# A change to a kernel

A Trainium2 kernel in raw Bass. Each change is traced through the code before it is run; then its result is given, and at the end why.

## The inputs

From the reference program:

~~~python
D_MODEL = 1024
BATCH = 1
SEQ = 512
DEPTH = 1
GLA_HEADS = 4
GLA_DK = 128
GLA_DV = 256
GLA_GATE_RANK = 16
GLA_GATE_NORM = 16.0
GLA_CHUNK = 64
SWA_HEADS = 16
SWA_KV_HEADS = 4
SWA_HEAD_DIM = 64
SWA_WINDOW = 128
SWA_BLOCK = 128
ROPE_THETA = 500000.0
ROPE_DIM = SWA_HEAD_DIM // 4
PEER_HEADS = 8
PEER_NKEYS = 128
PEER_EXPERTS = PEER_NKEYS * PEER_NKEYS
PEER_QDIM = 256
PEER_TOPK = 16
PEER_TOKEN_BLOCK = 128
NORM_EPS = 1e-6
GLA_KW = GLA_HEADS * GLA_DK
GLA_VW = GLA_HEADS * GLA_DV
SWA_QW = SWA_HEADS * SWA_HEAD_DIM
SWA_KVW = SWA_KV_HEADS * SWA_HEAD_DIM
IN_SPLITS = (GLA_KW, GLA_KW, GLA_VW, GLA_VW, GLA_GATE_RANK, SWA_QW, SWA_KVW, SWA_KVW, D_MODEL, D_MODEL)
IN_WIDTH = sum(IN_SPLITS)
IN_SPLIT_POINTS = tuple(int(v) for v in np.cumsum(IN_SPLITS)[:-1])
N_HEADS_A = 8
HEAD_DIM_A = 64
ROPE_DIM_A = HEAD_DIM_A // 4
NOPE_DIM_A = HEAD_DIM_A - ROPE_DIM_A
KV_RANK = 128
IDX_HEADS = 8
IDX_DIM = 32
IDX_ROPE_DIM = IDX_DIM // 4
TOPK_MAX = 256
N_HEADS_B = 8
def setup_inputs(seed=0):
    out = dict(first_inputs(seed))
    for name, value in second_inputs(seed + 1).items():
        if name != "x":
            out[name + "_2"] = value
    return out
def setup_inputs(seed=0):
    import zlib
    import numpy as np
    out = dict(_drawn_inputs(seed))
    spreads = {}
    factors = {'norm_mix_g': 3.385,
     'b_gk': 3.519,
     'gla_norm_g': 6.246,
     'q_norm_g': 8.0,
     'k_norm_g': 8.0,
     'attn_sinks': 64.0,
     'norm_ffn_g': 8.0,
     'w_peer_q': 3.375,
     'peer_sub_keys': 3.372,
     'peer_u': 3.667,
     'peer_v': 3.343,
     'g_mix_2': 3.458,
     'g_kv_2': 28.946,
     'g_out_a_2': 64.0,
     'g_out_b_2': 64.0,
     'g_ffn_2': 37.198}
    for name, (base, spread) in spreads.items():
        noise = np.random.default_rng([zlib.crc32(name.encode()), seed]).standard_normal(out[name].shape)
        drawn = base * np.exp(spread * noise) if base else spread * noise
        out[name] = jnp.asarray(drawn.astype(out[name].dtype))
    for name, factor in factors.items():
        out[name] = (out[name] * factor).astype(out[name].dtype)
    return out
~~~

## The kernel

This version passes the check below. Parts that the changes do not touch are left out, as marked.

~~~python
from contextlib import ExitStack
import numpy as np
import concourse.bass as bass
from concourse import mybir
F32 = mybir.dt.float32
F32R = mybir.dt.float32r
F16 = mybir.dt.float16
I32 = mybir.dt.int32
U32 = mybir.dt.uint32
ALU = mybir.AluOpType
ACT = mybir.ActivationFunctionType
AX = mybir.AxisListType
T, D = 512, 1024
NB = T // 128
NC = D // 128
EPS = 1e-6
NEG = -1e30
GONE = -3e38
THETA = 500000.0
MAGIC = 12582912.0
# ... lines 21 to 26 stand in the diff
    cols, at = [], {}
    def add(name, a):
        a = np.asarray(a, np.float32).reshape(128, -1)
        at[name] = (sum(c.shape[1] for c in cols), a.shape[1])
# ... lines 31 to 53 left out
class Steps:
    def __init__(self, sem, points):
        self.sem, self.points, self.n = sem, points, 0
    def up(self, *names, by=1):
        self.n += by
        for name in names:
            self.points[name] = (self.sem, self.n)
        return by
    def now(self):
        return self.sem, self.n
class Waits:
    def __init__(self, engine):
        self.engine, self.seen = engine, {}
    def wait_ge(self, sem, value):
        if value > self.seen.get(id(sem), 0):
            self.engine.wait_ge(sem, value)
            self.seen[id(sem)] = value
# ... lines 71 to 75 left out
def build(nc, inp, out, at, gbuf, hbuf, xbuf, mod_d):
    with ExitStack() as ctx:
        ncst = sum(n for _, n in at.values())
        cst = ctx.enter_context(nc.sbuf_tensor("cst", [128, ncst], F32))
        Xt = ctx.enter_context(nc.sbuf_tensor("xres", [128, NB * D], F32))
        Hh = ctx.enter_context(nc.sbuf_tensor("ht_hi", [128, NC * T], F32R))
        Hl = ctx.enter_context(nc.sbuf_tensor("ht_lo", [128, NC * T], F32R))
# ... lines 83 to 88 left out
        PSt = ctx.enter_context(nc.psum_tensor("ps", [128, 8 * 512], F32))
        points = {}
        all_steps = {}
        def steps(name):
            if name not in all_steps:
                all_steps[name] = Steps(ctx.enter_context(nc.semaphore(name)), points)
            return all_steps[name]
        def at_point(*name):
            return points[name] if counted else points.get(name, (None, 0))
        counted = False
        P, A, V, G = steps("pe_done"), steps("act_done"), steps("dve_done"), steps("pool_done")
        dm_x = [steps(f"x_landed{b}") for b in range(NB)]
        dm_cst = steps("constants_landed")
        dm_slot = [steps(f"unit_landed{i}") for i in range(R)]
        dm_h = [steps(f"h_kept{i}") for i in range(2)]
        dm_g = [steps(f"g_stored{i}") for i in range(2)]
        dm_gl = [steps(f"g_landed{i}") for i in range(3)]
        dm_hl = [steps(f"h_landed{i}") for i in range(2)]
# ... lines 107 to 112 stand in the diff
            o, n = at[name]
            return cst[:, o:o + n]
        def at_(o, n):
            assert o + n <= SCR
            return scr[:, o:o + n]
# ... lines 118 to 122 left out
        def row(name):
            return inp[name] if len(inp[name].shape) == 1 else inp[name].rearrange("o d -> (o d)")
        X = Xt[:, :].rearrange("p (b d) -> p b d", b=NB)
        HTh = Hh[:, :].rearrange("p (c t) -> p c t", c=NC)
        HTl = Hl[:, :].rearrange("p (c t) -> p c t", c=NC)
        ident = c("ident")
        one = c("one")
        bank_of, user, held, turn = {}, {}, set(), [0]
        def psum(key):
            b = bank_of.get(key, 0)
            return PSt[:, b * 512:(b + 1) * 512]
# ... lines 134 to 144 left out
        units, number = [], {}
# ... lines 146 to 188 left out
        before = dict(zip(split_units[2:], split_units))
# ... lines 190 to 222 left out
        def matmuls(e, ps, pairs, *names):
            n = len(pairs)
            for i, (l, r) in enumerate(pairs):
                ins = e.matmul(ps, l, r, start=(i == 0), stop=(i == n - 1))
            if names:
                ins.then_inc(P.sem, P.up(*names))
        def three(lh, ll, rh, rl):
            return [(lh, rh), (lh, rl), (ll, rh)]
# ... lines 231 to 235 left out
        def rows_major(e, w, key, wv, n, blk, *names):
            ps = bank(w, key)
            tk = slice(blk * 128, (blk + 1) * 128)
            matmuls(e, ps[:, 0:n], [x for cc in range(NC) for x in three(
                HTh[:, cc, tk], HTl[:, cc, tk], wv[0][:, cc, 0:n], wv[1][:, cc, 0:n])], ("ps", key), *names)
        def transposes(e, w, key, srcs, *names):
            ps = bank(w, key)
            for j, src in enumerate(srcs):
                ins = e.transpose(ps[:, j * 128:(j + 1) * 128], src, ident)
            ins.then_inc(P.sem, P.up(("ps", key), *names))
        def put_act(e, w, key, dst, src, *names, func=ACT.Copy):
            w.wait_ge(*at_point("ps", key))
            e.activation(dst, src, func).then_inc(A.sem, A.up(("free", key), *names))
# ... lines 249 to 268 left out
            e.reciprocal(ss, ss).then_inc(V.sem, V.up(("rstd", tag)))
        def root_act(e, w, tag, ss):
# ... lines 271 to 277 stand in the diff
                self.sq = at_(o + 4 + 2 * D, D)
            def pe(self, e, w):
                for b in range(NB):
                    w.wait_ge(*at_point("row", self.tag, b))
                    h = self.hb[b % 2]
# ... lines 283 to 299 left out
            def dve_root(self, e, w):
                w.wait_ge(*at_point("squares", self.tag))
                mean_dve(e, w, self.tag, self.ss, D)
            def dve(self, e, w):
                w.wait_ge(*at_point(*self.ready))
                w.wait_ge(*at_point("rstd", self.tag))
# ... lines 306 to 311 stand in the diff
                    if self.shift is not None:
                        ins.then_inc(V.sem, V.up())
                        w.wait_ge(*V.now())
                        ins = e.tensor_tensor(h, h, self.shift, ALU.add)
                    ins.then_inc(V.sem, V.up(("row", self.tag, b)))
# ... lines 317 to 319 left out
            def low(self, e, w, b):
                for j0 in (0, 4):
                    k = (self.tag, b, j0)
                    tk = slice(b * 128, (b + 1) * 128)
# ... lines 324 to 329 left out
        def sp_row(e, name, dst, src):
            s = steps(name)
            e.dma_start(dst, src.partition_broadcast(128)).then_inc(s.sem, s.up((name,), by=16))
# ... lines 333 to 368 left out
        def gla_pe(e, w):
# ... lines 370 to 403 left out
            for blk in range(NB):
                ps = bank(w, ("att", blk))
                for h in range(4):
                    names = [("ps", ("att", blk))] if h == 3 else []
                    tk = slice(blk * 128, (blk + 1) * 128)
# ... lines 409 to 426 left out
                                     P.sem, P.up(("ps", ("o", blk, h))))
# ... lines 428 to 430 left out
                                     P.sem, P.up(("ps", ("s", blk, half, h)), ("scan_pe",)))
# ... lines 432 to 681 left out
                    ins.then_inc(P.sem, P.up(("ps", ("pv", n, g)), ("pv_pe", n)))
# ... lines 683 to 948 left out
        def mod_pool(e, w, n):
# ... lines 950 to 964 left out
            e.tensor_tensor(sums[k], tm[:, 0, :], tm[:, 1, :], ALU.add).then_inc(G.sem, G.up(("mod_summed", n)))
        def modulated_sp(e, w, tag, part, o, o_tmp, g_name):
# ... lines 967 to 969 left out
            e.dma_start(at_(o, 2 * D), mod_d[3072 * part:3072 * part + 2 * D].partition_broadcast(128)).then_inc(
                s.sem, s.up(by=16))
            e.dma_start(at_(o_tmp, D), row(g_name).partition_broadcast(128)).then_inc(s.sem, s.up(("mod_in", tag), by=16))
        def modulated_dve(e, w, tag, o, o_tmp):
            gs = at_(o + D, D)
            w.wait_ge(*at_point("mod_in", tag))
            e.scalar_tensor_tensor(out=gs, in0=gs, scalar=1.0, in1=at_(o_tmp, D), op0=ALU.add, op1=ALU.mult).then_inc(
# ... lines 977 to 1003 stand in the diff
        order = list(peer_order())
        late = {u for kind, u, j, x in order if kind == "up" and j == 0 and x}
        class Peer:
            def __init__(self, tag, nq, norm, gate):
                self.tag, self.nq, self.norm, self.gate = tag, nq, norm, gate
                self.QP = at_(0 if nq == 16 else 12288, nq * 512).rearrange("p (b j t) -> p b j t", b=NB, j=nq)
                self.SCS = [at_(2048 * r, 2048) for r in range(NB)]
                o = 8192
                self.S2 = at_(o + 2048, 2048).rearrange("p (g n) -> p g n", g=16)
                self.CA = at_(o + 4096, 2048).rearrange("p (h a b) -> p h a b", h=8, a=16)
                self.EQ = at_(o + 6144, 2048).rearrange("p (h a b) -> p h a b", h=8, a=16)
                self.C2 = self.S2.rearrange("p g n -> p (g n)").rearrange("p (h n) -> p h n", h=8)
                self.CAf = self.CA.rearrange("p h a b -> p h (a b)")
                o += 8192
                self.T16 = at_(o, 256).rearrange("p (g k) -> p g k", g=16)
                self.I16 = at_(o + 256, 256).bitcast(U32).rearrange("p (g k) -> p g k", g=16)
                self.F16 = at_(o + 512, 256)
                self.BV = at_(o + 768, 128).rearrange("p (h k) -> p h k", h=8)
                self.BP = at_(o + 896, 128).bitcast(U32).rearrange("p (h k) -> p h k", h=8)
                self.HL = [at_(o + 1024 + 128 * r, 128) for r in range(2)]
                self.HF = [at_(o + 1280 + 128 * r, 128) for r in range(2)]
                self.IX = [at_(o + 1536 + 128 * r, 128) for r in range(2)]
# ... lines 1026 to 1050 stand in the diff
                    w.wait_ge(*self.pt("keys_zero"))
                    s = steps("keys2_landed")
                    for r in range(2):
                        e.dma_start(self.kd[64 * r:64 * r + 64, 128 * r:128 * r + 128], inp[f"peer_keys{r + 1}_2"]).then_inc(
                            s.sem, s.up((tag, "keys"), by=16))
                for kind, a, b, _ in order:
                    if kind == "up":
# ... lines 1058 to 1063 left out
                        if b == 1 and self.nq == 16 and a <= 48:
                            mod_sp(e, w, a)
                    if kind == "spread" and a >= 4 and a % 4 < 2:
# ... lines 1067 to 1075 stand in the diff
                        self.fetch(e, w, (u + 1) // 2 + 1)
                    if u == 0:
                        self.fetch(e, w, 1)
                    load(e, w, U[tag + "v", u] + R + 1)
# ... lines 1080 to 1095 stand in the diff
                gs = slice(8 * m, 8 * m + 8)
                s = dm_g[u % 2]
                w.wait_ge(*self.pt("spread", 4 * u + 3))
                e.dma_start(gbuf[gs, :, u, :].rearrange("g p n -> p g n"),
                            self.GS[u % 2].rearrange("p (g j) t -> p g (j t)", j=4)[:, gs, :]).then_inc(
# ... lines 1101 to 1109 stand in the diff
                if g >= 3:
                    w.wait_ge(*self.pt("g_used", g - 3))
                s = dm_gl[g % 3]
                e.dma_start(self.GB[g % 3].rearrange("p b j t -> p (b j t)"), gbuf[g].rearrange("p b n -> p (b n)")).then_inc(
                    s.sem, s.up((self.tag, "g_landed", g), by=16))
                if g >= 2:
                    w.wait_ge(*self.pt("weighed", 2 * g - 3))
                for u in (2 * g, 2 * g + 1):
                    w.wait_ge(*self.pt("kept", u))
                s = dm_hl[g % 2]
                e.dma_start(self.HB[g % 2].rearrange("p j t -> p (j t)"), hbuf[g]).then_inc(
                    s.sem, s.up((self.tag, "h_landed", g), by=16))
            def pe(self, e, w):
                tag, nq = self.tag, self.nq
# ... lines 1124 to 1139 left out
                for tb in range(NB):
                    for q in range(4):
                        ps = bank(w, (tag, "sc", tb, q))
                        for m in range(n):
# ... lines 1144 to 1146 left out
                            if nq == 16 and (tb, j) == (NB - 1, nq - 1):
                                names.append(("slot", mk))
                            matmuls(e, ps[:, m * wd:(m + 1) * wd], [(self.QP[:, tb, j, :], kv)], *names)
                for kind, a, b, _ in order:
                    if kind == "up":
# ... lines 1152 to 1160 stand in the diff
                m = U[self.tag + "u", u]
                w.wait_ge(*at_point("lo", m))
# ... lines 1163 to 1176 stand in the diff
                    ps = bank(w, key)
                    for t in range(4):
                        names = [("ps", key)] if t == 3 else []
                        matmuls(e, ps[:, t * 128:(t + 1) * 128],
                                [(OH[:, g, 0, t, :], GO[:, g, x, t, :]) for x in range(2)], *names)
            def down_pe(self, e, w):
                tag = self.tag
                for u in range(NU):
                    m = U[tag + "v", u]
                    w.wait_ge(*self.pt("weighed", u))
# ... lines 1187 to 1198 stand in the diff
                                ins = e.matmul(PSt[:, b * 512:(b + 1) * 512], l, r, start=(u == 0 and k == 0),
                                               stop=(u == NU - 1 and k == 5), skip_group_check=True)
                            if u == NU - 1:
                                ins.then_inc(P.sem, P.up(("ps", (tag, "y", b)), ("used", m)))
                            elif b == 7:
                                ins.then_inc(P.sem, P.up(("used", m), (tag, "down", u)))
            def act(self, e, w):
                tag, nq = self.tag, self.nq
# ... lines 1207 to 1220 left out
                for kind, a, b, _ in order:
                    if kind == "up":
                        self.up_act(e, w, a, b)
                        if b == 1 and nq == 16 and a <= 48:
                            mod_act(e, w, a)
                    if kind == "pick" and b == 15:
# ... lines 1227 to 1235 stand in the diff
                            e.activation(self.RT[:, gs, r, :, :], bc(src, [128, 32, 4, 2]), ACT.Copy).then_inc(
                                A.sem, A.up((tag, "routes", a)))
# ... lines 1238 to 1252 stand in the diff
                for g in range(2):
                    key = (self.tag, "sp", i, g)
                    t0 = 8 * (i % 4) + 4 * g
                    w.wait_ge(*at_point("ps", key))
                    if u >= 2:
                        w.wait_ge(*self.pt("g", u - 2))
                    e.activation(self.GS[u % 2][:, :, t0:t0 + 4].rearrange("p i t -> p t i"),
                                 psum(key).rearrange("p (t i) -> p t i", t=4), ACT.Copy, scale=1.0 / GATE).then_inc(
                                     A.sem, A.up(("free", key), (self.tag, "spread", i)))
# ... lines 1262 to 1274 left out
            def dve(self, e, w):
                tag, nq = self.tag, self.nq
# ... lines 1277 to 1284 left out
                for kind, a, b, _ in order:
                    if kind == "up":
                        if b == (1 if a in late else 0):
                            split_lo(e, w, U[tag + "u", a] + 1)
                        if b == 1 and nq == 16 and a <= 48:
# ... lines 1290 to 1298 stand in the diff
                            e.scalar_tensor_tensor(
# ... lines 1300 to 1306 stand in the diff
                tag = self.tag
                SC = self.SCS[tb].rearrange("p (g n) -> p g n", g=16)
                if i == 0:
                    w.wait_ge(*self.pt("scored", tb))
# ... lines 1311 to 1320 left out
                if i == 11:
# ... lines 1322 to 1324 left out
                    e.tensor_scalar(self.HL[1].bitcast(U32), BPf, 15, None, ALU.bitwise_and).then_inc(V.sem, V.up())
                if i in (11, 13):
# ... lines 1327 to 1329 left out
                    e.tensor_copy(self.HF[r], self.HL[r].bitcast(U32)).then_inc(V.sem, V.up())
# ... lines 1331 to 1333 left out
                if i in (12, 14):
                    r = (i - 11) // 2
                    Fv = self.F16.rearrange("p (h s k) -> p h s k", h=8, s=2)
                    w.wait_ge(*V.now())
# ... lines 1338 to 1344 stand in the diff
                if i == 15:
                    GA = self.GA
                    e.tensor_tensor(GA, self.BV, bc(self.BV[:, :, 0:1], [128, 8, 16]), ALU.subtract).then_inc(
                        V.sem, V.up((tag, "less_max", tb)))
                    w.wait_ge(*self.pt("gate_exp", tb))
                    e.tensor_reduce(self.sm, GA, AX.X, ALU.add).then_inc(V.sem, V.up())
# ... lines 1351 to 1353 left out
                    e.tensor_tensor(GA, GA, bc(self.sm.unsqueeze(2), [128, 8, 16]), ALU.mult).then_inc(
                        V.sem, V.up((tag, "picked", tb)))
            def top16(self, e, w, i, n, src, work, vals, idx):
                w.wait_ge(*V.now())
                for g in range(n):
                    if i == 0:
                        ins = e.max(vals[:, g, 0:8], src[:, g, :])
                    if i == 1:
                        ins = e.max_index(idx[:, g, 0:8], vals[:, g, 0:8], src[:, g, :])
                    if i == 2:
                        ins = e.match_replace(work[:, g, :], vals[:, g, 0:8], src[:, g, :], GONE)
                    if i == 3:
                        ins = e.max(vals[:, g, 8:16], work[:, g, :])
# ... lines 1367 to 1376 stand in the diff
                e.tensor_tensor(OH.rearrange(pairs, d=2),
                                bc(self.iota16.rearrange("p (i d) -> p i d", d=2).unsqueeze(1), [128, 16, 64, 2]),
                                bc(self.RT[:, gs, :, :, :].rearrange("p g r t d -> p (g r t) d").unsqueeze(2), [128, 16, 64, 2]),
                                ALU.is_equal).then_inc(V.sem, V.up())
                w.wait_ge(*V.now())
                for g in range(2):
                    names = [(self.tag, "one_hot", i)] if g else []
                    oh = OH[:, g, 1:2, :, :].rearrange("p x t (i d) -> p x t i d", d=2)
                    e.tensor_tensor(GO[:, g, :, :, :].rearrange("p x t (i d) -> p x t i d", d=2), bc(oh, [128, 2, 4, 64, 2]),
                                    bc(self.RG[:, 2 * i + g, :, :, :].unsqueeze(3), [128, 2, 4, 64, 2]), ALU.mult).then_inc(
                                        V.sem, V.up(*names))
            def down_dve(self, e, w):
                tag = self.tag
                for u in range(NU + 1):
                    if u < NU:
# ... lines 1392 to 1402 stand in the diff
                    if self.gate is None:
                        e.tensor_tensor(xv, xv, psum((tag, "y", b)), ALU.add).then_inc(
                            V.sem, V.up(("free", (tag, "y", b)), (tag, "x", blk)))
                    else:
                        y = at_(1024 + 512 * b, 512)
                        e.tensor_tensor(y, psum((tag, "y", b)), self.gate_in[:, s * 512:(s + 1) * 512], ALU.mult).then_inc(
                            V.sem, V.up(("free", (tag, "y", b)), (tag, "yg", b)))
            def weigh_dve(self, e, w, u):
                g = u // 2
                w.wait_ge(*self.pt("g_landed", g))
                w.wait_ge(*self.pt("h_landed", g))
# ... lines 1414 to 1420 stand in the diff
                    e.tensor_tensor(self.Wp[u % 4][:, 1, j, :], hv, self.Wp[u % 4][:, 0, j, :].bitcast(F32),
                                    ALU.subtract).then_inc(V.sem, V.up((self.tag, "weighed", u)))
            def pool(self, e, w):
                tag = self.tag
# ... lines 1425 to 1441 stand in the diff
            for b in range(NB):
                w.wait_ge(*at_point("p1", "x", b))
                e.dma_start(xbuf[b], X[:, b, :]).then_inc(dm_xs[b].sem, dm_xs[b].up(("x_stored", b), by=16))
# ... lines 1445 to 1462 left out
        LF = at_(6784, 512).rearrange("p (b n) -> p b n", b=NB)
# ... lines 1464 to 1521 left out
        def mixers_pe(e, w):
# ... lines 1523 to 1557 left out
            for sb in range(NB):
                ins = e.matmul(ps[:, sb * 128:512], LF[:, sb, :], c("uo")[:, 0:512 - sb * 128],
                               start=(sb == 0), stop=(sb == NB - 1), skip_group_check=True)
            ins.then_inc(P.sem, P.up(("ps", "cum")))
# ... lines 1562 to 1625 left out
        def mixers_act(e, w):
# ... lines 1627 to 1693 left out
            for i in range(COUNT + 3):
# ... lines 1695 to 1708 left out
                if i < COUNT:
# ... lines 1710 to 1712 left out
                    for hh in range(4):
                        ins = e.activation(SS[:, hh, :], SS[:, hh, :], ACT.Exp, bias=nrow[r][:, hh:hh + 1],
                                           accum_out=den[r][:, hh:hh + 1])
# ... lines 1716 to 1845 left out
                    e.tensor_scalar(AM[n], SCW[:, 0:L], -2e38, NEG, ALU.is_gt, ALU.mult).then_inc(V.sem, V.up(("chosen",)))
# ... lines 1847 to 1900 left out
        def mixed_act(e, w):
            w.wait_ge(*at_point("mix_out"))
            for blk in range(NB):
                for s in range(2):
                    if blk or s:
                        w.wait_ge(*A.now())
                    e.activation(TB[:, 0, :], MIX[:, blk, 512 * s:512 * s + 512], ACT.Square,
                                 accum_out=ssm[:, 2 * blk + s:2 * blk + s + 1]).then_inc(A.sem, A.up(("squares", "mix")))
# ... lines 1909 to 1915 left out
        def mixed_dve(e, w):
# ... lines 1917 to 1931 left out
            for s in range(4):
                split_lo(e, w, U["wo2", s] + 1)
                for blk in range(NB):
# ... lines 1935 to 1942 left out
                    xv = X[:, blk, s * 256:(s + 1) * 256]
                    e.tensor_tensor(xv, xv, y, ALU.add).then_inc(V.sem, V.up(("mixed", blk)))
        def mixed_low(e, w, blk):
            for j0 in (0, 4):
                k = ("mt", blk, j0)
# ... lines 1948 to 1961 stand in the diff
            w.wait_ge(*at_point("squares", "out"))
            mean_dve(e, w, "out", ssf, D)
            w.wait_ge(*V.now())
            w.wait_ge(*at_point("final_gain"))
# ... lines 1966 to 1968 left out
        def final_sp(e, w):
            for b in range(NB):
                w.wait_ge(*at_point("out", b))
                e.dma_start(out[0, b * 128:(b + 1) * 128, :], X[:, b, :]).then_inc(
                    dm_out[b].sem, dm_out[b].up(("out_stored", b), by=16))
# ... lines 1974 to 2048 left out
        turn[0] = 0
# ... lines 2050 to 2066 left out
def _arrays(inputs):
    a = {k: np.asarray(v) for k, v in inputs.items()}
    table, at = const_table()
    def up_rows(u):
        u = u.reshape(128, 64, 2, NC, 128)
        return np.ascontiguousarray(u.transpose(1, 4, 3, 2, 0)).reshape(64, 128, UNIT)
    sent = {"cst": table}
    for k in NAMES:
        sent[k] = a[k]
# ... lines 2076 to 2081 stand in the diff
    sent["w_uk_2"] = np.ascontiguousarray(a["w_uk_2"][0].transpose(1, 2, 0))
# ... lines 2083 to 2088 stand in the diff
         "c_2", "positions_2", "w_ada_2", "b_ada_2", "g_mix_2", "w_in_2", "g_kv_2", "w_uk_2", "w_uv_2", "b_forget_2",
         "g_out_a_2", "g_out_b_2", "w_out_2", "g_ffn_2", "w_peer_q_2", "peer_keys1_2", "peer_keys2_2", "peer_u_2",
         "peer_v_2", "g_final_2"]
def make(nc, sent, at):
# ... lines 2093 to 2100 stand in the diff
def kernel(**inputs):
    import concourse.bacc as _bacc
    from concourse.bass_utils import run_bass_kernel_spmd as _run
    sent, at = _arrays(inputs)
# ... lines 2105 to 2108 left out
~~~

## The check

Each version is built for the chip and then run in the instruction-level simulator with its race detector on. The run must end, and the outputs must be finite and agree with the reference within bounds. A version can fail by a data race, a semaphore race, a deadlock, NaN or inf, wrong values, a read of memory that it has not written, or a refusal by the build. The simulator fills memory that was never written with NaN and refuses most reads of bytes that still belong to an earlier tile.

## Change 1, to the kernel above

~~~diff
--- before.py
+++ after.py
@@ -21,6 +21,7 @@
 TWO_PI = 6.283185307179586
 R = 2
 UNIT = 2048
+ND = T - 128
 GATE = 2.0 ** 15
 def const_table():
     p = np.arange(128)
@@ -107,6 +108,7 @@
         dm_mw = [steps(f"ada_landed{i}") for i in range(2)]
         dm_mb = [steps(f"ada_bias_landed{i}") for i in range(4)]
         dm_md = [steps(f"mod_stored{i}") for i in range(2)]
+        dm_rows = [steps(f"rows_landed{i}") for i in range(5)]
         dm_xs = [steps(f"x_stored{b}") for b in range(NB)]
         dm_out = [steps(f"out_stored{b}") for b in range(NB)]
         def c(name):
@@ -271,7 +273,8 @@
             w.wait_ge(*at_point("mean", tag))
             e.activation(ss, ss, ACT.Sqrt).then_inc(A.sem, A.up(("root", tag)))
         class Norm:
-            def __init__(self, tag, gain, shift, o, rows, ready):
+            def __init__(self, tag, gain, shift, o, rows, ready, kept=False):
+                self.kept = kept
                 self.tag, self.gain, self.shift, self.rows, self.ready = tag, gain, shift, rows, ready
                 self.ss = at_(o, 4)
                 self.hb = [at_(o + 4, D), at_(o + 4 + D, D)]
@@ -306,6 +309,8 @@
                 for b in range(NB):
                     if b >= 2:
                         w.wait_ge(*at_point("turned", self.tag, b - 2))
+                    if b == 2 and self.kept:
+                        w.wait_ge(*at_point("row_kept", self.tag))
                     h = self.hb[b % 2]
                     ins = e.scalar_tensor_tensor(out=h, in0=X[:, b, :], scalar=self.ss[:, b:b + 1], in1=self.gain,
                                                  op0=ALU.mult, op1=ALU.mult)
@@ -977,27 +982,49 @@
                 V.sem, V.up(("modulated", tag)))
         NU = 64
         LAST = 2 * NU - 6
+        SLOTS = 128
+        STEPS = ND // 8
+        GROUPS = ND // 32
         def peer_order():
-            at_u, owed = 0, 0.0
+            at_u, slot, owed, debt = 0, 0, 0.0, 0.0
+            costs = [3.0] * 5 + [2.5] + [2.7] * 5 + [3.0, 4.4, 3.0, 4.4, 8.0]
+            one_step, one_dot = 2.7, 1.4
+            rest = (NB - 1) * sum(costs) + STEPS * one_step
+            pace = (sum(costs) + rest + SLOTS * one_dot) / LAST
+            each = rest / (SLOTS - 4)
             def due(cost, late):
-                nonlocal at_u, owed
+                nonlocal at_u, slot, owed, debt
                 owed += cost
-                while owed >= 3.45:
-                    owed -= 3.45
-                    if at_u < LAST:
-                        yield "up", at_u // 2, at_u % 2, late
-                        at_u += 1
-            costs = [3.0] * 5 + [2.5] + [2.7] * 5 + [3.0, 4.4, 3.0, 4.4, 8.0]
+                if chosen:
+                    debt += cost
+                while True:
+                    if debt >= each and slot < SLOTS:
+                        debt -= each
+                        yield "dot", slot, 0, 0
+                        slot += 1
+                        owed += one_dot
+                    elif owed >= pace:
+                        owed -= pace
+                        if at_u < LAST:
+                            yield "up", at_u // 2, at_u % 2, late
+                            at_u += 1
+                    else:
+                        break
+            chosen = False
             for tb in range(NB):
                 for i, cost in enumerate(costs):
                     yield "pick", tb, i, 0
                     yield from due(cost, False)
                 yield "turn", tb, 0, 0
-            for i in range(64):
+                chosen = True
+            for i in range(STEPS):
                 yield "spread", i, 0, 0
-                yield from due(3.45, True)
-            yield "spread", 64, 0, 0
-            yield "spread", 65, 0, 0
+                yield from due(one_step, True)
+            yield "spread", STEPS, 0, 0
+            yield "spread", STEPS + 1, 0, 0
+            while slot < SLOTS:
+                yield "dot", slot, 0, 0
+                slot += 1
             while at_u < 2 * NU:
                 yield "up", at_u // 2, at_u % 2, False
                 at_u += 1
@@ -1026,25 +1053,36 @@
                 self.GA = at_(o + 1792, 128).rearrange("p (h k) -> p h k", h=8)
                 self.sm = at_(o + 1920, 8)
                 o += 2048
-                self.RT = at_(o, 1024).bitcast(F16).rearrange("p (g r t d) -> p g r t d", r=2, t=4, d=2)
-                self.RG = at_(o + 1024, 1024).bitcast(F16).rearrange("p (g x t d) -> p g x t d", x=2, t=4, d=2)
+                self.RT = at_(o, 768).bitcast(F16).rearrange("p (g r t d) -> p g r t d", r=2, t=4, d=2)
+                self.RG = at_(o + 768, 768).bitcast(F16).rearrange("p (g x t d) -> p g x t d", x=2, t=4, d=2)
                 self.iota16 = at_(o - 64, 64).bitcast(F16)
-                self.WT = at_(o + 2048, 2048).rearrange("p (r j t) -> p r j t", r=2, j=2)
+                self.WT = at_(o + 1536, 4 * ND).rearrange("p (r j t) -> p r j t", r=2, j=2)
                 self.GS = [at_(4096 * r, 4096).rearrange("p (i t) -> p i t", t=32) for r in range(2)]
-                self.OH = [at_(8192 + 2048 * r, 1024).bitcast(F16).rearrange("p (g r t i) -> p g r t i", g=2, r=2, t=4)
-                           for r in range(4)]
-                self.GO = [at_(9216 + 2048 * r, 1024).bitcast(F16).rearrange("p (g x t i) -> p g x t i", g=2, x=2, t=4)
-                           for r in range(4)]
-                self.GB = [at_(12288 + 2048 * r, 2048).rearrange("p (b j t) -> p b j t", b=16, j=4) for r in range(3)]
-                self.HB = [at_(22528 + 2048 * r, 2048).rearrange("p (j t) -> p j t", j=4) for r in range(2)]
+                self.OH = [at_(10240 + 2048 * r, 1024).bitcast(F16).rearrange("p (g r t i) -> p g r t i", g=2, r=2, t=4)
+                           for r in range(3)]
+                self.GO = [at_(11264 + 2048 * r, 1024).bitcast(F16).rearrange("p (g x t i) -> p g x t i", g=2, x=2, t=4)
+                           for r in range(3)]
+                self.GB = [at_(12288 + 4 * ND * r, 4 * ND).rearrange("p (b j t) -> p b j t", b=GROUPS, j=4) for r in range(3)]
+                self.HB = [at_(22528 + 4 * ND * r, 4 * ND).rearrange("p (j t) -> p j t", j=4) for r in range(2)]
                 Wp = [Hh[:, 2048 * r:2048 * r + 2048] for r in range(2)] + [Hl[:, 2048 * r:2048 * r + 2048] for r in range(2)]
-                self.Wp = [x.rearrange("p (s j t) -> p s j t", s=2, j=2) for x in Wp]
+                self.Wp = [x[:, 0:4 * ND].rearrange("p (s j t) -> p s j t", s=2, j=2) for x in Wp]
                 self.kd = at_(8192, 256)
                 self.gate_in = at_(0, D)
+                self.EID = c("cmask").bitcast(U32)
+                self.W0 = c("u64")
+                self.HD = c("band")[:, 0:128]
+                self.UR = [at_(x, D) for x in (8192, 9216, 21504)]
+                self.VR = [at_(x, D) for x in (8192, 9216, 21504, 10240, 11264)]
+                self.XR = at_(1024, D)
+                self.u_table = inp[tag + "_rows_u"]
+                self.v_table = inp["peer_v" if nq == 16 else "peer_v_2"].rearrange("o e d -> (o e) d")
             def pt(self, *name):
                 return at_point(self.tag, *name)
             def sp(self, e, w):
                 tag = self.tag
+                w.wait_ge(*at_point(*self.norm.rows[0][0]))
+                s = dm_xs[0]
+                e.dma_start(xbuf[0], X[:, 0, :]).then_inc(s.sem, s.up((tag, "x_saved"), by=16))
                 for m in range(U[tag + "q", 0], U[tag + "u", 0]):
                     load(e, w, m + R + 1)
                 if self.nq == 8:
@@ -1067,9 +1105,11 @@
                         self.store(e, w, a // 4 - 1, 2 * (a % 4))
                         self.store(e, w, a // 4 - 1, 2 * (a % 4) + 1)
                 self.keep(e, w, NU - 1)
+                w.wait_ge(*self.pt("dotted", SLOTS - 1))
+                s = dm_x[0]
+                e.dma_start(X[:, 0, :] if self.gate is None else self.XR, xbuf[0]).then_inc(
+                    s.sem, s.up((tag, "x_back"), by=16))
                 if self.gate is not None:
-                    w.wait_ge(*self.pt("g", 14))
-                    w.wait_ge(*self.pt("g", 15))
                     sp_row(e, "gate_row", self.gate_in, self.gate)
                 for u in range(NU):
                     if u % 2 and (u + 1) // 2 + 1 <= NU // 2 - 1:
@@ -1080,16 +1120,14 @@
                     if u == 8:
                         self.later_sp(e, w)
             def later_sp(self, e, w):
-                w.wait_ge(*self.pt("g", 14))
-                w.wait_ge(*self.pt("g", 15))
                 if self.nq == 16:
                     modulated_sp(e, w, "n2", 0, 4096, 6144, "g_mix_2")
                 else:
-                    sp_row(e, "final_gain", at_(8192, D), row("g_final_2"))
+                    sp_row(e, "final_gain", gf, row("g_final_2"))
             def keep(self, e, w, u):
                 w.wait_ge(*self.pt("gelu", u))
                 s = dm_h[u % 2]
-                e.dma_start(hbuf[u // 2][:, 1024 * (u % 2):1024 * (u % 2) + 1024],
+                e.dma_start(hbuf[u // 2][:, 2 * ND * (u % 2):2 * ND * (u % 2) + 2 * ND],
                             self.WT[:, u % 2, :, :].rearrange("p j t -> p (j t)")).then_inc(
                                 s.sem, s.up((self.tag, "kept", u), by=16))
             def store(self, e, w, u, m):
@@ -1101,9 +1139,9 @@
                                 s.sem, s.up((self.tag, "g", u), by=16))
             def fetch(self, e, w, g):
                 if g == 0:
-                    w.wait_ge(*self.pt("spread", 63))
-                    w.wait_ge(*self.pt("g", 14))
-                    w.wait_ge(*self.pt("g", 15))
+                    w.wait_ge(*self.pt("spread", STEPS - 1))
+                    w.wait_ge(*self.pt("g", GROUPS - 2))
+                    w.wait_ge(*self.pt("g", GROUPS - 1))
                     if self.nq == 16:
                         w.wait_ge(*at_point("mod", 0))
                         w.wait_ge(*at_point("mod", 1))
@@ -1152,9 +1190,9 @@
                         self.up_pe(e, w, a, b)
                         if b == 1 and nq == 16 and a <= 48:
                             mod_pe(e, w, a)
-                    if kind == "turn":
+                    if kind == "turn" and a:
                         self.turn_pe(e, w, a)
-                    if kind == "spread" and a < 64:
+                    if kind == "spread" and a < STEPS:
                         self.spread_pe(e, w, a)
                 self.down_pe(e, w)
             def up_pe(self, e, w, u, j):
@@ -1163,14 +1201,14 @@
                 uh, ul = [x.rearrange("p (c j n) -> p c j n", c=NC, j=2) for x in halves(m)]
                 key = (self.tag, "up", u, j)
                 ps = bank(w, key)
-                matmuls(e, ps, [x for cc in range(NC) for x in three(
-                    uh[:, cc, j, :], ul[:, cc, j, :], HTh[:, cc, :], HTl[:, cc, :])],
+                matmuls(e, ps[:, 0:ND], [x for cc in range(NC) for x in three(
+                    uh[:, cc, j, :], ul[:, cc, j, :], HTh[:, cc, 128:T], HTl[:, cc, 128:T])],
                     ("ps", key), *([("used", m)] if j else []))
             def turn_pe(self, e, w, tb):
                 w.wait_ge(*self.pt("picked", tb))
                 transposes(e, w, (self.tag, "rt", tb), [self.IX[0], self.IX[1], self.GA.rearrange("p h k -> p (h k)")])
             def spread_pe(self, e, w, i):
-                OH, GO = self.OH[i % 4], self.GO[i % 4]
+                OH, GO = self.OH[i % 3], self.GO[i % 3]
                 w.wait_ge(*self.pt("one_hot", i))
                 for g in range(2):
                     key = (self.tag, "sp", i, g)
@@ -1187,12 +1225,12 @@
                     w.wait_ge(*at_point("lo", m))
                     vh, vl = [x.rearrange("p (j n) -> p j n", j=2) for x in halves(m)]
                     Wp = self.Wp[u % 4]
-                    for blk in range(NB):
+                    for blk in range(1, NB):
                         for s in range(2):
                             b = 2 * blk + s
                             if u == 0:
                                 take_bank(w, b, (tag, "y", b))
-                            tk, sl = slice(blk * 128, (blk + 1) * 128), slice(s * 512, (s + 1) * 512)
+                            tk, sl = slice((blk - 1) * 128, blk * 128), slice(s * 512, (s + 1) * 512)
                             pairs = [x for j in range(2) for x in three(
                                 Wp[:, 0, j, tk], Wp[:, 1, j, tk], vh[:, j, sl], vl[:, j, sl])]
                             for k, (l, r) in enumerate(pairs):
@@ -1227,9 +1265,9 @@
                         w.wait_ge(*self.pt("less_max", a))
                         GA = self.GA
                         e.activation(GA, GA, ACT.Exp).then_inc(A.sem, A.up((tag, "gate_exp", a)))
-                    if kind == "turn":
+                    if kind == "turn" and a:
                         key = (tag, "rt", a)
-                        gs = slice(32 * a, 32 * a + 32)
+                        gs = slice(32 * a - 32, 32 * a)
                         w.wait_ge(*at_point("ps", key))
                         for r in range(2):
                             src = psum(key)[:, 128 * r:128 * r + 128].rearrange("p (g t) -> p g t", t=4).unsqueeze(3)
@@ -1238,15 +1276,17 @@
                         src = psum(key)[:, 256:384].rearrange("p (g t) -> p g t", t=4).unsqueeze(3)
                         e.activation(self.RG[:, gs, 0, :, :], bc(src, [128, 32, 4, 2]), ACT.Copy, scale=GATE).then_inc(
                             A.sem, A.up(("high", key)))
-                    if kind == "spread" and a < 64:
+                    if kind == "spread" and a < STEPS:
                         self.spread_act(e, w, a)
+                w.wait_ge(*self.pt("dotted", SLOTS - 1))
+                e.activation(self.HD, self.HD, ACT.Gelu).then_inc(A.sem, A.up((tag, "dots_gelu")))
                 self.down_act(e, w)
             def up_act(self, e, w, u, j):
                 if j == 0:
                     split_hi(e, w, U[self.tag + "u", u] + 1)
                 if u >= 2:
                     w.wait_ge(*self.pt("kept", u - 2))
-                put_act(e, w, (self.tag, "up", u, j), self.WT[:, u % 2, j, :], psum((self.tag, "up", u, j)),
+                put_act(e, w, (self.tag, "up", u, j), self.WT[:, u % 2, j, :], psum((self.tag, "up", u, j))[:, 0:ND],
                         (self.tag, "gelu", u), func=ACT.Gelu)
             def spread_act(self, e, w, i):
                 u = i // 4
@@ -1290,9 +1330,13 @@
                             mod_dve(e, w, a)
                     if kind == "pick":
                         self.pick(e, w, a, b)
-                    if kind == "turn":
+                    if kind == "turn" and a == 0:
+                        self.number(e, w)
+                    if kind == "dot":
+                        self.dot(e, w, a)
+                    if kind == "turn" and a:
                         key = (tag, "rt", a)
-                        gs = slice(32 * a, 32 * a + 32)
+                        gs = slice(32 * a - 32, 32 * a)
                         w.wait_ge(*at_point("high", key))
                         for d in range(2):
                             names = [("free", key), (tag, "routed", a)] if d else []
@@ -1300,7 +1344,7 @@
                                 out=self.RG[:, gs, 1, :, d], in0=psum(key)[:, 256:384].rearrange("p (g t) -> p g t", t=4),
                                 scalar=GATE, in1=self.RG[:, gs, 0, :, d], op0=ALU.mult, op1=ALU.subtract).then_inc(
                                     V.sem, V.up(*names))
-                    if kind == "spread" and a < 64:
+                    if kind == "spread" and a < STEPS:
                         self.spread_dve(e, w, a)
                 self.down_dve(e, w)
             def pick(self, e, w, tb, i):
@@ -1338,7 +1382,7 @@
                     e.tensor_tensor(self.EQ, self.EQ, bc(Fv[:, :, r, :].unsqueeze(2), [128, 8, 16, 16]), ALU.mult).then_inc(
                         V.sem, V.up())
                     w.wait_ge(*V.now())
-                    if tb:
+                    if tb >= 2:
                         w.wait_ge(*at_point("ps", (tag, "rt", tb - 1)))
                     e.tensor_reduce(self.IX[r].rearrange("p (h k) -> p h k", h=8), self.EQ, AX.X, ALU.add).then_inc(
                         V.sem, V.up())
@@ -1367,10 +1411,47 @@
                     if i == 4:
                         ins = e.max_index(idx[:, g, 8:16], vals[:, g, 8:16], work[:, g, :])
                 ins.then_inc(V.sem, V.up())
+            def number(self, e, w):
+                w.wait_ge(*V.now())
+                e.scalar_tensor_tensor(out=self.HD, in0=self.IX[0], scalar=128.0, in1=self.IX[1], op0=ALU.mult,
+                                       op1=ALU.add).then_inc(V.sem, V.up())
+                e.tensor_copy(self.W0, self.GA.rearrange("p h k -> p (h k)"))
+                w.wait_ge(*V.now())
+                e.tensor_copy(self.EID, self.HD).then_inc(V.sem, V.up((self.tag, "numbered")))
+            def dot(self, e, w, k):
+                ur = self.UR[k % len(self.UR)]
+                w.wait_ge(*at_point("row_kept", self.norm.tag))
+                w.wait_ge(*self.pt("u_row", k))
+                if k == 0:
+                    w.wait_ge(*V.now())
+                e.scalar_tensor_tensor(out=ur, in0=ur, scalar=1.0, in1=X[:, 0, :], op0=ALU.mult, op1=ALU.mult,
+                                       accum_out=self.HD[:, k:k + 1]).then_inc(V.sem, V.up((self.tag, "dotted", k)))
+            def add_row(self, e, w, k):
+                vr = self.VR[k % len(self.VR)]
+                wk = self.W0[:, k:k + 1]
+                x0 = X[:, 0, :]
+                if k == 0:
+                    w.wait_ge(*self.pt("dots_gelu"))
+                    e.tensor_tensor(self.W0, self.W0, self.HD, ALU.mult).then_inc(V.sem, V.up())
+                    w.wait_ge(*self.pt("x_back"))
+                w.wait_ge(*self.pt("v_row", k))
+                w.wait_ge(*V.now())
+                if k == 0 and self.gate is not None:
+                    ins = e.tensor_scalar(x0, vr, wk, None, ALU.mult)
+                else:
+                    ins = e.scalar_tensor_tensor(out=x0, in0=vr, scalar=wk, in1=x0, op0=ALU.mult, op1=ALU.add)
+                names = [(self.tag, "x", 0)] if k == SLOTS - 1 and self.gate is None else []
+                ins.then_inc(V.sem, V.up((self.tag, "added", k), *names))
+                if k == SLOTS - 1 and self.gate is not None:
+                    w.wait_ge(*at_point("gate_row"))
+                    w.wait_ge(*V.now())
+                    e.tensor_tensor(x0, x0, self.gate_in, ALU.mult).then_inc(V.sem, V.up())
+                    w.wait_ge(*V.now())
+                    e.tensor_tensor(x0, x0, self.XR, ALU.add).then_inc(V.sem, V.up((self.tag, "x", 0)))
             def spread_dve(self, e, w, i):
-                OH, GO = self.OH[i % 4], self.GO[i % 4]
+                OH, GO = self.OH[i % 3], self.GO[i % 3]
                 gs = slice(2 * i, 2 * i + 2)
-                w.wait_ge(*(at_point("ps", (self.tag, "sp", i - 4, 1)) if i >= 4 else self.pt("routed", NB - 1)))
+                w.wait_ge(*(at_point("ps", (self.tag, "sp", i - 3, 1)) if i >= 3 else self.pt("routed", NB - 1)))
                 w.wait_ge(*self.pt("routes", NB - 1))
                 w.wait_ge(*self.pt("iota4"))
                 pairs = "p g r t (i d) -> p (g r t) i d"
@@ -1392,11 +1473,14 @@
                         self.weigh_dve(e, w, u)
                     if u:
                         split_lo(e, w, U[tag + "v", u - 1] + 1)
+                    if u >= 2:
+                        for k in range(min(SLOTS, 9 * (u - 2) // 4), min(SLOTS, 9 * (u - 1) // 4)):
+                            self.add_row(e, w, k)
                     if u == 9 and self.nq == 16:
                         modulated_dve(e, w, "n2", 4096, 6144)
                 if self.gate is not None:
                     w.wait_ge(*at_point("gate_row"))
-                for b in range(8):
+                for b in range(2, 8):
                     blk, s = b // 2, b % 2
                     xv = X[:, blk, s * 512:(s + 1) * 512]
                     w.wait_ge(*at_point("ps", (tag, "y", b)))
@@ -1414,7 +1498,7 @@
                 for j in range(2):
                     m = (2 * u + j) % 4
                     hv = self.HB[g % 2][:, m, :]
-                    e.tensor_tensor(hv.rearrange("p (b t) -> p b t", b=16), hv.rearrange("p (b t) -> p b t", b=16),
+                    e.tensor_tensor(hv.rearrange("p (b t) -> p b t", b=GROUPS), hv.rearrange("p (b t) -> p b t", b=GROUPS),
                                     self.GB[g % 3][:, :, m, :], ALU.mult).then_inc(
                                         V.sem, V.up((self.tag, "wh", u, j), *([(self.tag, "g_used", g)] if m == 3 else [])))
                     w.wait_ge(*self.pt("w_high", u, j))
@@ -1425,17 +1509,39 @@
                 if self.nq == 8:
                     w.wait_ge(*at_point("ht", self.norm.tag))
                     e.memset(self.kd, 0.0).then_inc(G.sem, G.up((tag, "keys_zero")))
+                w.wait_ge(*at_point("row", self.norm.tag, 0))
+                w.wait_ge(*self.pt("x_saved"))
+                e.tensor_copy(X[:, 0, :], self.norm.hb[0]).then_inc(G.sem, G.up(("row_kept", self.norm.tag)))
                 for kind, a, b, _ in order:
                     if kind == "up" and b == 1 and self.nq == 16 and a <= 48:
                         mod_pool(e, w, a)
+                    if kind == "turn" and a == 0:
+                        w.wait_ge(*self.pt("numbered"))
+                        w.wait_ge(*self.pt("scored", NB - 1))
+                        for k in range(len(self.UR)):
+                            self.gather(e, w, "u_row", self.u_table, self.UR, k)
+                    if kind == "dot" and a + len(self.UR) < SLOTS:
+                        w.wait_ge(*self.pt("dotted", a))
+                        self.gather(e, w, "u_row", self.u_table, self.UR, a + len(self.UR))
+                w.wait_ge(*self.pt("dotted", SLOTS - 1))
+                w.wait_ge(*at_point("ps", (tag, "sp", STEPS - 1, 1)))
+                for k in range(SLOTS):
+                    if k >= len(self.VR):
+                        w.wait_ge(*self.pt("added", k - len(self.VR)))
+                    self.gather(e, w, "v_row", self.v_table, self.VR, k)
                 if self.gate is not None:
-                    for b in range(8):
+                    for b in range(2, 8):
                         xv = X[:, b // 2, (b % 2) * 512:(b % 2) * 512 + 512]
                         w.wait_ge(*self.pt("yg", b))
                         e.tensor_tensor(xv, xv, at_(1024 + 512 * b, 512), ALU.add).then_inc(G.sem, G.up((tag, "x", b // 2)))
-        norm_p1 = Norm("p1n", at_(14336, D), None, 0, [[("joined", b)] for b in range(NB)], ("ffn_gain",))
+            def gather(self, e, w, name, table, rows, k):
+                s = dm_rows[k % len(rows)]
+                e.indirect_dma_start(rows[k % len(rows)], None, table,
+                                     bass.IndirectOffsetOnAxis(ap=self.EID[:, k:k + 1], axis=0)).then_inc(
+                                         s.sem, s.up((self.tag, name, k), by=16))
+        norm_p1 = Norm("p1n", at_(14336, D), None, 0, [[("joined", b)] for b in range(NB)], ("ffn_gain",), kept=True)
         norm_2 = Norm("n2", at_(5120, D), at_(4096, D), 0, [[("p1", "x", b)] for b in range(NB)], ("modulated", "n2"))
-        norm_p2 = Norm("p2n", at_(9344, D), at_(8320, D), 5112, [[("mixed", b)] for b in range(NB)], ("modulated", "p2n"))
+        norm_p2 = Norm("p2n", at_(9344, D), at_(8320, D), 5112, [[("mixed", b)] for b in range(NB)], ("modulated", "p2n"), kept=True)
         peer1 = Peer("p1", 16, norm_p1, None)
         peer2 = Peer("p2", 8, norm_p2, mod_d[5 * D:6 * D])
         def sp_store_x(e, w):
@@ -1948,14 +2054,14 @@
                 tk = slice(blk * 128, (blk + 1) * 128)
                 put_lo(e, w, k, HTl[:, j0:j0 + 4, tk], psum(k).rearrange("p (k t) -> p k t", k=4), HTh[:, j0:j0 + 4, tk],
                        ("ht", "mix"))
-        gf = at_(8192, D)
-        ssf = at_(9216, 4)
+        gf = at_(5120, D)
+        ssf = at_(6144, 4)
         def final_act(e, w):
             for b in range(NB):
                 w.wait_ge(*at_point("p2", "x", b))
                 if b:
                     w.wait_ge(*A.now())
-                e.activation(at_(10240, D), X[:, b, :], ACT.Square, accum_out=ssf[:, b:b + 1]).then_inc(
+                e.activation(at_(7168, D), X[:, b, :], ACT.Square, accum_out=ssf[:, b:b + 1]).then_inc(
                     A.sem, A.up(("squares", "out")))
             root_act(e, w, "out", ssf)
         def final_dve(e, w):
@@ -2076,6 +2182,7 @@
     sent["w_in"] = a["w_in"][0]
     sent["peer_sub_keys"] = np.ascontiguousarray(a["peer_sub_keys"][0].reshape(16, 128, 128).transpose(2, 0, 1))
     sent["peer_u"] = up_rows(a["peer_u"][0])
+    sent["p1_rows_u"] = a["peer_u"][0]
     sent["w_in_2"] = a["w_in_2"][0]
     sent["c_2"] = np.ascontiguousarray(a["c_2"].reshape(NC, 128).T)
     sent["positions_2"] = np.ascontiguousarray(a["positions_2"].reshape(NB, 128).T)
@@ -2083,6 +2190,7 @@
     sent["peer_keys1_2"] = np.ascontiguousarray(a["peer_keys1_2"][0].T)
     sent["peer_keys2_2"] = np.ascontiguousarray(a["peer_keys2_2"][0].T)
     sent["peer_u_2"] = up_rows(a["peer_u_2"][0])
+    sent["p2_rows_u"] = a["peer_u_2"][0]
     return sent, at
 NAMES = ["x", "norm_mix_g", "w_in", "w_gk2", "b_gk", "gla_norm_g", "q_norm_g", "k_norm_g", "attn_sinks",
          "w_branch_a", "w_branch_b", "w_out", "norm_ffn_g", "w_peer_q", "peer_sub_keys", "peer_u", "peer_v",
@@ -2093,8 +2201,8 @@
     inp = {k: nc.dram_tensor(f"in_{k}", v.shape, mybir.dt.from_np(v.dtype), kind="ExternalInput").ap()
            for k, v in sent.items()}
     out = nc.dram_tensor("out_x", (1, T, D), F32, kind="ExternalOutput").ap()
-    gbuf = nc.dram_tensor("gbuf", (32, 128, 16, 128), F32, kind="Internal").ap()
-    hbuf = nc.dram_tensor("hbuf", (32, 128, 2048), F32, kind="Internal").ap()
+    gbuf = nc.dram_tensor("gbuf", (32, 128, ND // 32, 128), F32, kind="Internal").ap()
+    hbuf = nc.dram_tensor("hbuf", (32, 128, 4 * ND), F32, kind="Internal").ap()
     xbuf = nc.dram_tensor("xbuf", (NB, 128, D), F32, kind="Internal").ap()
     mod_d = nc.dram_tensor("mod_d", (6 * D,), F32, kind="Internal").ap()
     build(nc, inp, out, at, gbuf, hbuf, xbuf, mod_d)
~~~

### Trace

1. Hunks in diff order.
- `ND = T - 128` = 384; new semaphores `dm_rows[0..4]`.
- `Norm` gains `kept`; its DVE loop waits on `row_kept` at b == 2.
- `peer_order` gains "dot" events; `SLOTS` 128, `STEPS` 48, `GROUPS` 12.
- `Peer` scratch is moved: RT, RG, WT, OH, GO (3 slots), GB, HB. New are EID, W0, HD (over constants), UR, VR, XR.
- `sp`: saves X block 0 to `xbuf[0]` and later brings it back. Waits on g 14 and 15 are removed or renumbered.
- PE: `up_pe` takes tokens 128..511; `down_pe` uses banks 2..7; "turn" skips block 0.
- ACT: RT/RG index 32a-32; Gelu on HD.
- DVE: `number`, `dot`, `add_row`; the IX wait starts at tb >= 2.
- Pool: copies hb[0] into X block 0 and issues the row gathers.
- `gf`, `ssf` and the square scratch move; `p1_rows_u`, `p2_rows_u` are sent; gbuf and hbuf shrink.

2. Scratch in columns. T16 starts at 16384 and the block ends at 18432. RT is 18432..19200, RG 19200..19968, and WT is 1536 long, 19968..21504. UR[2] is 21504..22528, and HB begins at 22528. UR[0] and UR[1] are 8192..10240, below S2 at 10240. No live overlap appears during the picks. Three OH/GO slots run 10240..16384, over S2, CA and EQ, which the picks have finished with by then.

3. Is VR[3], at 10240..11264, filled while OH slot 0 is still read? Pool waits for `at_point("ps", (tag, "sp", STEPS - 1, 1))`, which is i = 47. The Trainium skill's TensorE page states that matmuls complete in program order, so i = 45, the last user of slot 0, is done too. That closes it.

4. Gather ring for u. At "turn" 0, Pool waits on `numbered` and `scored` of block 3 and then issues k = 0, 1, 2 on dm_rows 0, 1, 2. At dot event a, Pool waits on `dotted` a and issues a + 3; dot 0 leads to gather 3 in slot 0, dot 60 to gather 63, dot 124 to gather 127. `dot` k waits on `u_row` k, so each semaphore has one transfer in flight. For v, k >= 5 waits on `added` k-5. The last is k = 127 after 122. The counts hold.

5. `number`: HD = 128*IX0 + IX1, at most 16383, exact in fp32. EID is written after a wait on HD's value. Block 1's overwrite of IX comes later on the same DVE queue, after further waits on V, and block 0 now has no transpose reading IX. So the change to `tb >= 2` drops nothing needed. The widths of constants cmask and u64, and any later use of them, stand in omitted lines.

6. `add_row` trips: u = 2 gives range(0, 2), u = 3 gives range(2, 4), u = 30 gives range(63, 65), u = 58 gives range(126, 128). All 128 are covered, and k = 127 publishes `(tag, "x", 0)` or goes on to the gate multiply and XR.

7. Now the new wait in `Norm.dve`: `if b == 2 and self.kept: w.wait_ge(*at_point("row_kept", self.tag))`. It protects hb[0], which row 2 overwrites. The only place that publishes `row_kept` is Pool: `e.tensor_copy(X[:, 0, :], self.norm.hb[0]).then_inc(G.sem, G.up(("row_kept", self.norm.tag)))`. It waits on `("row", tag, 0)`, which DVE publishes at b = 0, and on `x_saved`, which SP publishes after `self.norm.rows[0][0]`.

For p1, nq is 16, so the `if self.nq == 8` block is skipped and the copy is the first thing in Pool's `pool`. DVE finishes rows 0 and 1, Pool copies row 0, and DVE goes on to row 2. The first peer passes this point.

8. Does the same order hold for p2? `norm_p2` also has `kept=True`, and `peer2` has nq = 8. Pool's program there begins:
`if self.nq == 8:`
`w.wait_ge(*at_point("ht", self.norm.tag))`
`e.memset(self.kd, 0.0)...("keys_zero")`
and only after that come the added waits and the copy that raises `row_kept`. Pool is thus held first on `ht` of p2n.

9. What does `ht` of p2n stand for? `Steps.up` does `self.points[name] = (self.sem, self.n)`, so a name without a block index keeps the last value published. In the printed `mixed_low` such a name, `("ht", "mix")`, is published for each block and half. The publishing line in `Norm.low` is left out, but the name waited on carries the tag only. The memset's target supports the same reading: kd is 8192..8448, overlapping the shift of p2n at 8320..9344, which every row 0..3 reads. A wait that lets kd be cleared must follow row 3. So `ht` needs the transposed halves of all four blocks.

Those halves come from `Norm.pe`, which has `for b in range(NB): w.wait_ge(*at_point("row", self.tag, b))`. Blocks 2 and 3 therefore need rows 2 and 3.

10. By hand for p2n: DVE makes row 0 and row 1, then at b = 2 passes `turned` 0 and stops on `row_kept`. PE transposes blocks 0 and 1 and stops on `row` 2. `ht` for blocks 2 and 3 is never published. Pool stands on `ht`, ahead of the copy in its own queue. So row 2 needs `row_kept`, `row_kept` needs Pool to pass `ht`, and `ht` needs row 2.

Could another engine raise G to the awaited value? The wait is on the Pool semaphore at the copy's own count, and only Pool's instructions raise G; Pool is stopped. Could Pool issue the copy early? The wait sits before it in program order, and the Trainium skill describes GPSIMD's queue as strict FIFO. Nothing breaks the circle.

11. Remaining places, briefly. XR (1024..2048) lies in GS[0], and p2's removed g waits rely on `fetch` 0, whose call stands in omitted lines. X block 0 is written back only after the SP wait on `dotted` 127. y for b = 2..7 is 2048..5120, gf 5120..6144, ssf 6144..6148, squares 7168..8192: disjoint. The PSUM banks taken for y are 2..7 and are read for b in range(2, 8), which matches.

12. Weighing: steps 2 to 6 and 11 show no certain fault before the second peer. Step 10's cycle holds on every schedule, since it rests on program order and three printed waits. Its one unseen piece is the publishing line of `ht`, whose meaning the kd overlap fixes. The forecast is that the first peer completes and the run stops for ever in the normalisation before the second.

Verdict before the run: it deadlocks (chance of passing: 4 in 100).

### Result

The version deadlocked.

~~~text
DeadlockException: Deadlock detected!
simulate(): machine quiescent with 60 timeline(s) still parked — deadlock:
  core 0 I-1054: parked on SemWait { wait: SyncWait { sync_type: semaphore, id: 102, ant_name: Some("dve_done"), wait_mode: sem_ge_imm, wait_value: Some(1771), wait_reg: None }, receive_overhead_ns: 0 }
  core 0 I-23983: parked on SemWait { wait: SyncWait { sync_type: semaphore, id: 102, ant_name: Some("dve_done"), wait_mode: sem_ge_imm, wait_value: Some(1762), wait_reg: None }, receive_overhead_ns: 29 }
~~~

## Trying a fix

Step 10 found it. Two `dve_done` waits, 1771 and 1762, are shown of 60 parked timelines; likely 1762 is row 2 of `p2n`. Pool must copy row 0 before waiting on `ht`; moving the copy up keeps both hb[0] and kd guarded.

~~~diff
--- before.py
+++ after.py
@@ -1507,10 +1507,10 @@
             def pool(self, e, w):
                 tag = self.tag
+                w.wait_ge(*at_point("row", self.norm.tag, 0))
+                w.wait_ge(*self.pt("x_saved"))
+                e.tensor_copy(X[:, 0, :], self.norm.hb[0]).then_inc(G.sem, G.up(("row_kept", self.norm.tag)))
                 if self.nq == 8:
                     w.wait_ge(*at_point("ht", self.norm.tag))
                     e.memset(self.kd, 0.0).then_inc(G.sem, G.up((tag, "keys_zero")))
-                w.wait_ge(*at_point("row", self.norm.tag, 0))
-                w.wait_ge(*self.pt("x_saved"))
-                e.tensor_copy(X[:, 0, :], self.norm.hb[0]).then_inc(G.sem, G.up(("row_kept", self.norm.tag)))
                 for kind, a, b, _ in order:
                     if kind == "up" and b == 1 and self.nq == 16 and a <= 48:
~~~

The copy now needs only row 0 and `x_saved`, both raised without row 2, so `row_kept` frees DVE and `ht` follows. `kd` is still cleared after `ht`. The two Pool counts swap, and their named points follow `G.up`. The second peer runs for the first time, so its gated path through XR, `gate_row` and block 0 could hide another fault; its ranges look disjoint and its waits look complete where they are printed. Chance of passing: 85 in 100.

The patched version passed the check.

The run confirms the repair: every wait is met, and no race or wrong value is reported in the simulator; the patched version was not run on a chip. The patch cures the fault. It adds no wait and undoes no line of the change's purpose; only `keys_zero` now comes after the copy in Pool's queue. Reading 1762 as row 2 of `p2n` guessed at left-out lines, and no run tested it.

## Why change 1 failed

The deciding rule comes from the code: waits run in program order on an engine, and a count raised only behind a wait that itself needs that count, here through DVE and PE, never arrives. Before the change `Norm.dve` had no wait on `row_kept`, so Pool could stand on `ht` until all rows were made. A chip would hang too: the Trainium skill's debugging page lists an unsatisfiable set of semaphore waits as a cause of hangs.

The trace in hindsight. The trace's verdict was right. Step 10 decided it, after step 8 put the `ht` wait ahead of the copy. Step 9 rested on a left-out line, the publisher of `ht`; the deadlock and the repair, which only reorders around that wait, bear out its reading. Step 5 left the widths and later use of the constants open, and step 11 left the call of `fetch`; the patched version keeps both, and the check raised nothing there. Recounted: 128*127 + 127 = 16383; range(126, 128) at u = 58; WT 4*384 = 1536, ending at 21504; all stand.

To carry over. When a wait is added that one engine must release, read that engine's program from its top for every variant: check that no earlier wait in its queue needs what the new wait holds back, here the `nq == 8` block.
